# A change to a kernel

A Trainium2 kernel in raw Bass. Each change is traced through the code before it is run; then its result is given, and at the end why.

## The inputs

From the reference program:

~~~python
D_MODEL = 1024
BATCH = 1
SEQ = 256
DEPTH = 4
CHUNK = 64
N_MIXERS = 3
EPS = 1e-6
N_FOX = (DEPTH + 2) // 3
N_S5 = (DEPTH + 1) // 3
N_POOL = DEPTH // 3
FOX_HEADS = 16
FOX_HEAD_DIM = D_MODEL // FOX_HEADS
Q_BLOCK = 128
FOX_IN = 3 * D_MODEL + FOX_HEADS
FORGET_BIAS_CENTER = 3.0
S5_GROUP = 16
S5_GROUPS = D_MODEL // S5_GROUP
S5_STATE = 64
S5_DT_MIN = 1e-3
S5_DT_MAX = 1e-1
POOL_WINDOWS = (2, 4, 8, 16)
POOL_GROUPS = len(POOL_WINDOWS)
POOL_WIDTH = D_MODEL // POOL_GROUPS
D_FF = -(-8 * D_MODEL // (3 * 256)) * 256
F32 = jnp.float32
DEPTH_2 = 2
ROPE_BASE = 10000.0
LN_EPS = 1e-5
NEG = -1e30
RET_HEADS = 4
RET_DIM = 64
RET_W = RET_HEADS * RET_DIM
MLA_HEADS = 8
MLA_NOPE = 64
MLA_ROPE = 32
MLA_V = 64
MLA_Q_RANK = 256
MLA_KV_RANK = 128
MLA_W = MLA_HEADS * MLA_V
MLSTM_HEADS = 4
MLSTM_DIM = 64
MLSTM_W = MLSTM_HEADS * MLSTM_DIM
MLSTM_CONV = 4
MIX_W = RET_W + MLA_W + MLSTM_W
D_IN = sum(IN_SIZES)
D_FF_2 = 2816
N_EXPERTS = 8
TOP_K = 2
D_FF_EXPERT = 3584
def setup_inputs(seed=0):
    out = dict(first_inputs(seed))
    for name, value in second_inputs(seed + 1).items():
        if name != "x":
            out[name + "_2"] = value
    return out
def setup_inputs(seed=0):
    import zlib
    import numpy as np
    out = dict(_drawn_inputs(seed))
    spreads = {}
    factors = {'s5_a_re': 62.792,
     'pool_b': 7.781,
     'ret_gn_w_2': 28.514,
     'mla_q_norm_w_2': 8.0,
     'mla_kv_norm_w_2': 8.0,
     'mlstm_conv_b_2': 8.0,
     'mlstm_b_i_2': 8.0,
     'mlstm_gn_w_2': 8.0,
     'ln1_w_2': 3.332,
     'ln1_b_2': 3.355,
     'ln2_w_2': 3.801,
     'ln2_b_2': 3.406}
    for name, (base, spread) in spreads.items():
        noise = np.random.default_rng([zlib.crc32(name.encode()), seed]).standard_normal(out[name].shape)
        drawn = base * np.exp(spread * noise) if base else spread * noise
        out[name] = jnp.asarray(drawn.astype(out[name].dtype))
    for name, factor in factors.items():
        out[name] = (out[name] * factor).astype(out[name].dtype)
    return out
~~~

## The kernel

This version passes the check below. Parts that the changes do not touch are left out, as marked.

~~~python
from contextlib import ExitStack
import numpy as np
import concourse.bass as bass
from concourse import mybir
P = 128
S = 256
TT = S // P
D = 1024
KD = D // P
DEPTH1 = 4
N_HEADS = 16
HD = 64
D_FF = 2816
# ... lines 14 to 25 left out
NEG = -1e30
RING = 3
PROB_X = 23552
SLOT = 6144
FC = 256
NSUB = FC // P
CAP = 88
EW = 896
ET = EW // P
ET_A = 4
# ... lines 36 to 41 stand in the diff
ALU = mybir.AluOpType
ACT = mybir.ActivationFunctionType
F32 = mybir.dt.float32
BF16 = mybir.dt.bfloat16
# ... lines 46 to 49 left out
def constant_table():
# ... lines 51 to 56 left out
    chunk = np.where(q < (k // 64 + 1) * 64, 0.0, NEG)
    late["mla_mask"] = np.concatenate([chunk, np.zeros((P, P)), chunk], 1)
    up = np.where(q >= k, 0.0, NEG)
# ... lines 60 to 107 left out
    at, out, n = {}, [], 0
    for part in (early, late):
# ... lines 110 to 132 left out
        self.count = {}
# ... lines 134 to 140 left out
    def up(self, name, n=1):
        self.count[name] = self.count.get(name, 0) + n
        return self.value(name)
# ... lines 144 to 146 left out
        reg, adds, before, rounds = self.loops.pop()
# ... lines 148 to 159 left out
def build(nc, inp, table, out):
# ... lines 161 to 163 left out
    with ctx:
        def sb(name, shape, dt=F32):
            return ctx.enter_context(nc.sbuf_tensor(name, shape, dt))
        def sem(name):
            return ctx.enter_context(nc.semaphore(name))
        ring = sb("ring", [P, RING, SLOT])
# ... lines 170 to 177 left out
        arena = sb("arena", [P, ARENA])
# ... lines 179 to 184 left out
        ps = ctx.enter_context(nc.psum_tensor("ps", [P, 8, 512], F32))
# ... lines 186 to 217 left out
        v_rows = cv(TT, D)
# ... lines 219 to 221 left out
        cv = Carve()
        cv(TT, D)
        silu = cv(2, NSUB * S)
        hid = cv(2, NSUB * S)
# ... lines 226 to 237 stand in the diff
        v_g = cv(8, GPT, CK, C5)
        k_all = cv(8, CK, C5)
        uT = cv(8, S)
        b_zip = cv(C5 + G5 * 2 * C5)
        cv.at = 25616
        s5p = cv(12, G5)
        a_re, a_im, dt5, mag, phi_hi, phi_lo, k_re, k_im, t0, t1, t2, t3 = (s5p[:, i, :] for i in range(12))
# ... lines 245 to 273 left out
        rowv = arena[:, 15360:17408].rearrange("p (a n) -> p a n", a=2)
# ... lines 275 to 321 left out
        loaded = [sem(f"slot_loaded{i}") for i in range(RING)]
        released = [sem(f"slot_released{i}") for i in range(RING)]
# ... lines 324 to 328 left out
        x_part = sem("x_quarters_ready")
        z_ready = sem("normalised_rows_ready")
        norm_loaded = sem("norm_vectors_loaded")
        gate_scaled = sem("gate_scaled")
        t_ready = sem("weight_sums_ready")
# ... lines 334 to 340 stand in the diff
        full_dve = sem("psum_full_for_dve")
        drained_act = sem("act_drained_psum")
        drained_dve = sem("dve_drained_psum")
        act_to_dve = sem("act_result_for_dve")
        dve_to_act = sem("dve_result_for_act")
        dve_to_pe = sem("dve_result_for_pe")
        act_step = sem("act_step_done")
        dve_step = sem("dve_step_done")
        gate_full = sem("gate_full")
        up_full = sem("up_full")
        silu_ready = sem("silu_ready")
        hid_ready = sem("hidden_ready")
# ... lines 353 to 369 left out
        rows_loaded = sem("row_vectors_loaded")
# ... lines 371 to 378 left out
        MAGIC = 1.5 * 2.0 ** 23
        PI = 3.1415925
        TWO_PI_HI, TWO_PI_LO = 6.28125, 2 * np.pi - 6.28125
        block = ctx.enter_context(nc.Block())
# ... lines 383 to 390 stand in the diff
            use = [0]
            sp.dma_start(x[:, :, :], inp["x"][0].rearrange("(t p) d -> p t d", p=P)).then_inc(x_loaded, 16)
            sp.dma_start(const[:, :], table[:, 0:n_early]).then_inc(const_loaded, 16)
            def slot_free():
                slot = use[0] % RING
                use[0] += 1
                if use[0] > RING:
                    sp.wait_ge(released[slot], t.up(f"released{slot}"))
                return slot
            def piece(w, c0, n, kt=KD):
                slot = slot_free()
                dst = ring[:, slot, 0:kt * n].rearrange("p (k n) -> p k n", n=n)
                src = w.rearrange("(k p) n -> p k n", p=P)[:, :, c0:c0 + n]
                cuts = [0, (kt + 2) // 3, (2 * kt + 2) // 3, kt] if kt > 2 else None
                if cuts:
                    for a, b in zip(cuts, cuts[1:]):
                        sp.dma_start(dst[:, a:b], src[:, a:b]).then_inc(loaded[slot], 16)
                else:
                    third = n // 4
                    for a, b in ((0, third), (third, 2 * third), (2 * third, n)):
                        sp.dma_start(dst[:, :, a:b], src[:, :, a:b]).then_inc(loaded[slot], 16)
            def chunk(gate, up, down, f0):
                slot = slot_free()
                for i, w in enumerate((gate, up)):
                    sp.dma_start(ring[:, slot, i * 2048:(i + 1) * 2048].rearrange("p (k n) -> p k n", n=FC),
                                 w.rearrange("(k p) n -> p k n", p=P)[:, :, bass.ds(f0, FC)]).then_inc(loaded[slot], 16)
                sp.dma_start(ring[:, slot, 4096:6144].rearrange("p (s n) -> p s n", n=D),
                             down[bass.ds(f0, FC), :].rearrange("(s p) n -> p s n", p=P)).then_inc(loaded[slot], 16)
            def ffn(key):
# ... lines 420 to 425 stand in the diff
                piece(w, 2048, 512)
                for c0 in (0, D, 512, D + 512):
                    piece(w, c0, 512)
                for c0 in (0, 512):
                    piece(inp["fox_w_out"][j], c0, 512)
            def s5():
                piece(inp["s5_w_in"][0], 0, 512)
                piece(inp["s5_w_in"][0], 512, 512)
                sp.wait_ge(taps_done, 1)
                for c0 in (0, D, 512, D + 512):
                    piece(inp["s5_w_glu"][0], c0, 512)
            def pool():
                piece(inp["pool_w"][0].rearrange("g c d -> (g c) d"), 0, S)
# ... lines 439 to 449 stand in the diff
                    piece(w, c0, n)
                piece(inp["mla_w_uq_2"][l], 0, 768, kt=2)
                piece(inp["mla_w_ukv_2"][l], 0, D, kt=1)
# ... lines 453 to 459 stand in the diff
                    for slot in PIECE_SLOTS[j]:
                        sp.wait_ge(released[slot], t.count[f"released{slot}"] + 1)
                else:
                    sp.wait_ge(z_ready, 4 * TT)
            def expert_stretch(gate, up, down, f0, first):
                def place(j):
                    if first:
                        place_free(j)
                    else:
                        sp.wait_ge(ex_released[j], t.up(f"ex_released{j}"))
                for j, (w, kh) in enumerate(((gate, 0), (up, 0), (gate, 1), (up, 1))):
# ... lines 471 to 479 left out
                sp.dma_start(pieces[5][:, 0:2 * D].rearrange("p (s n) -> p s n", n=D),
                             down[bass.ds(f0 + ET_A * P, 2 * P), :].rearrange("(p s) n -> p s n", s=2)).then_inc(ex_loaded[5], 16)
                sp.dma_start(pieces[5][:, 2 * D:3 * D], down[bass.ds(f0 + (ET - 1) * P, P), :]).then_inc(ex_loaded[5], 16)
            def moe_pass(b):
                for e in range(N_EXP):
                    gate, up, down = (inp[k][0, e] for k in ("moe_w_gate_2", "moe_w_up_2", "moe_w_down_2"))
                    done = 0
                    if b == e == 0:
                        expert_stretch(gate, up, down, 0, True)
                        done = 1
# ... lines 490 to 494 left out
            sp.wait_ge(overflow_ready, 1)
# ... lines 496 to 499 left out
            sp.wait_ge(out_ready, 1)
            sp.dma_start(out[0, 0:P, :], x[:, 0, :]).then_inc(out_stored, 16)
            sp.wait_ge(out_stored, 32)
        @block.scalar
        def _(act):
# ... lines 505 to 525 left out
            def then(ins):
                ins.then_inc(act_step, 1)
                act.wait_ge(act_step, t.up("act_step"))
# ... lines 529 to 548 left out
            def ffn(beside=None, fast=True):
                for c in range(N_CH):
                    par = t.count.get("gate_full", 0) % 2
                    t.up("gate_full")
                    act.wait_ge(gate_scaled, t.up("gate_scaled"))
                    g = gu[:, par, 0, :] if fast else silu[:, par, :]
                    act.activation(g, g, ACT.Silu).then_inc(silu_ready, 1)
                    if beside:
                        beside(c)
# ... lines 558 to 688 left out
            def turned_z(base, w, b, l):
                for j in (0, 2):
# ... lines 691 to 695 left out
                    last = drain(ins)
                return last
            def hybrid(l):
# ... lines 699 to 766 left out
                for c in range(4):
                    name, dst = ("ret_gn_w_2", c) if c < 2 else ("mlstm_gn_w_2", 4 + c)
# ... lines 769 to 866 left out
        def _(pe):
            t = Tally()
            use = [0]
            holder = {}
            def take():
                slot = use[0] % RING
                use[0] += 1
                pe.wait_ge(loaded[slot], t.up(f"loaded{slot}", 48))
                return slot
            def claim(*banks):
                for b in banks:
                    if b in holder:
                        pe.wait_ge(*holder.pop(b))
            def to_act(ins, *banks):
                ins.then_inc(full_act, 1)
                tk = (drained_act, t.up("drained_act"))
# ... lines 883 to 885 left out
            def to_dve(ins, *banks):
                ins.then_inc(full_dve, 1)
                tk = (drained_dve, t.up("drained_dve"))
                for b in banks:
                    holder[b] = tk
                return tk
            done_with = []
            def release(slot):
                done_with.append(slot)
            def carry(ins):
                if done_with:
                    ins.then_inc(released[done_with.pop()], 1)
                return ins
            def to_x(ins, part, bank):
                ins.then_inc(full_dve, 1)
                holder[bank] = (x_part, 4 * t.count["ver"] - 7 + part)
# ... lines 902 to 912 left out
            def rows(o, lhs, i, w, c0, n, kt=KD, k0=0, waits=()):
                for k in range(kt):
                    for first, tk in waits:
                        if k == first:
                            pe.wait_ge(*tk)
# ... lines 918 to 938 left out
            def xT_ready(tks):
                for tk in tks[2:]:
                    pe.wait_ge(*tk)
# ... lines 942 to 954 left out
            def scale_cols(b):
                pe.wait_ge(dve_to_pe, t.up("dve_to_pe"))
                claim(b)
                return to_dve(pe.matmul(ps[:, b, 0:S], lhsT=cst("ones"), rhs=r_diag[:, :, :].rearrange("p i n -> p (i n)"),
                                        start=True, stop=True), b)
            def turn_z(base):
                tks = []
                for i in range(TT):
                    pe.wait_ge(z_ready, t.up("z_ready"))
                    for j in range(4):
                        claim(base + j)
                        for kk in range(2):
                            k = 2 * j + kk
                            ins = pe.transpose(ps[:, base + j, (kk * TT + i) * P:(kk * TT + i + 1) * P],
                                               x[:, i, k * P:(k + 1) * P], ident)
                            if k == i == 0:
                                carry(ins)
# ... lines 972 to 978 stand in the diff
                h_par = h_of(t.count["hid_ready"] % 2)
                w = ring[:, slot, 4096:6144].rearrange("p (s n) -> p s n", n=D)
                def one(s, i, h):
                    return pe.matmul(ps[:, 4 + 2 * i + h, :], lhsT=h_par[:, s * S + i * P:s * S + (i + 1) * P],
                                     rhs=w[:, s, h * 512:(h + 1) * 512], start=(c == s == 0),
                                     stop=(c == N_CH - 1 and s == NSUB - 1), skip_group_check=True)
                if c < N_CH - 1:
                    for s in range(NSUB):
                        for i in range(TT):
                            for h in range(2):
                                ins = one(s, i, h)
                    ins.then_inc(released[slot], 1)
                    return
                t.up("ver")
                for h in range(2):
# ... lines 994 to 1003 stand in the diff
                slots = []
                for c in range(N_CH + 1):
                    if c < N_CH:
                        if c >= 4:
                            pe.wait_ge(turned_kept, c - 3)
                        par = (t.up("chunk") - 1) % 2
                        slot = take()
                        slots.append(slot)
                        claim(2 * par, 2 * par + 1)
                        for half, full in ((0, gate_full), (1, up_full)):
                            w = ring[:, slot, half * 2048:(half + 1) * 2048].rearrange("p (k n) -> p k n", n=FC)
                            for s in range(NSUB):
                                ins = feats(ps[:, 2 * par + half, s * S:(s + 1) * S], w, s * P, P, xT,
                                            waits=waits if c == half == s == 0 else ())
                            ins.then_inc(full, 1)
                        if c == 0:
                            scale_cols(4)
                    if c >= 1:
                        pe.wait_ge(hid_ready, t.count["hid_ready"] + 1)
# ... lines 1023 to 1081 stand in the diff
                    slot, w = wslot(512)
                    for i in range(TT):
                        b = 2 * c + i
                        claim(b)
                        to_x(rows(ps[:, b, :], mixT, i, w, 0, 512, waits=waits if b == 0 else ()), b, b)
                    release(slot)
            def fox(j):
# ... lines 1089 to 1091 left out
                to_dve(feats(ps[0:16, 7, 0:S], w, 512, 16, xT, waits=[(0, waits[1]), (4, waits[3])]), 7)
# ... lines 1093 to 1124 left out
                pe.wait_ge(dve_to_pe, t.up("dve_to_pe"))
# ... lines 1126 to 1195 left out
            def s5():
                waits = raw_xT((0, 1, 2, 3))
                for c in range(2):
                    slot, w = wslot(512)
                    for m in range(4):
# ... lines 1201 to 1207 left out
                        if m % 2 == 1:
                            tk = to_dve(ins, b)
# ... lines 1210 to 1213 left out
                for j in range(GPT):
# ... lines 1215 to 1222 left out
                    if j % 2:
                        tk = (to_act, to_dve)[j // 2 % 2](ins, j // 2)
# ... lines 1225 to 1293 left out
            def pool():
# ... lines 1295 to 1298 left out
                for j in range(4):
                    claim(j)
                    mix = cst(f"pool{WINDOWS[j]}")
                    for kk in range(2):
                        k = 2 * j + kk
                        o = ps[:, j, kk * S:(kk + 1) * S]
                        ins = pe.matmul(o, lhsT=xn[:, 0, k * P:(k + 1) * P], rhs=mix[:, 0:S], start=True, stop=False,
                                        skip_group_check=True)
# ... lines 1307 to 1325 left out
            def attend(pairs, scores, v_of, ahead=None, behind=None, bank=lambda h: 6 + h % 2, of_pair=None):
                pt = {}
                for i in range(pairs + 3):
# ... lines 1329 to 1344 left out
                    if i >= 3:
# ... lines 1346 to 1356 left out
                        old_tk, tk = (tk if h else None), to_dve(ins, b)
# ... lines 1358 to 1378 left out
            def hybrid(l, waits):
# ... lines 1380 to 1385 left out
                tk = to_act(ins, 4, 5)
# ... lines 1387 to 1532 left out
                slots = [wslot(512) for _ in range(2)]
# ... lines 1534 to 1564 left out
            def moe_pass(nth):
# ... lines 1566 to 1590 left out
                def sweep(j, kh, b0, frees, full):
# ... lines 1592 to 1594 left out
                    for f in range(ET):
                        w_f = w_pairs[:, :, f // 2, f % 2] if f < ET - 1 else w[:, :, f * P:(f + 1) * P]
                        bank, c0 = b0 + f // ET_A, f % ET_A * CAP
# ... lines 1598 to 1605 left out
                def down(j, s0, n, frees):
                    pe.wait_ge(ex_loaded[j], t.up(f"ex_loaded{j}", EX_LOADS[j]))
                    pe.wait_ge(hid_ready, t.up("hid_ready"))
                    w = pieces[j].rearrange("p (s n) -> p s n", n=D)
                    for m in range(KD):
                        o = ps[:, 4 + m // 4, (m % 4) * CAP:(m % 4 + 1) * CAP]
                        for s in range(n):
                            for h in HALVES:
                                ins = pe.matmul(o[h], lhsT=w[:, s, m * P + h.start:m * P + h.stop],
                                                rhs=hid_e[:, (s0 + s) * CAP:(s0 + s + 1) * CAP], start=False, stop=False,
                                                skip_group_check=True)
                                if m == s == h.start == 0:
                                    ins.then_inc(ex_released[frees], 1)
                    return ins
# ... lines 1620 to 1633 left out
                with pe.Fori(0, N_EXP) as e:
# ... lines 1635 to 1640 left out
                    for b in (4, 5):
                        pe.matmul(ps[:, b, :], lhsT=zeros[0:1, 0:P], rhs=zeros[0:1, :], start=True, stop=False,
                                  skip_group_check=True)
# ... lines 1644 to 1688 left out
            pe.matmul(pos, lhsT=cst("before"), rhs=sel.rearrange("p i e -> p (i e)"), start=True, stop=False,
                      skip_group_check=True)
# ... lines 1691 to 1699 left out
        def _(dve):
            t = Tally()
            def then(ins):
                ins.then_inc(dve_step, 1)
                dve.wait_ge(dve_step, t.up("dve_step"))
# ... lines 1705 to 1707 left out
            def signal(which, n=1):
                signal_op().then_inc(which, n)
            def drain(ins):
                ins.then_inc(drained_dve, 1)
                return t.up("drained_dve")
            def full():
                dve.wait_ge(full_dve, t.up("full_dve"))
            def raw_xT(g, banks, sums=True):
                for j, b in enumerate(banks):
# ... lines 1717 to 1721 left out
                    if sums and j == 1:
                        dve.wait_ge(drained_dve, t.value("drained_dve"))
                        token_sums(early=True)
                if sums:
                    dve.wait_ge(drained_dve, t.value("drained_dve"))
                    token_sums(early=False)
            def token_sums(early):
                (a11, a12), (a21, a22) = xA
                tt = dve.tensor_tensor
                if early:
                    tt(S3, a11, a21, ALU.subtract).then_inc(s_ready, 1)
                    t.up("s_ready")
                    return
                for o, a, b, op in ((S1, a21, a22, ALU.add), (S2, S1, a11, ALU.subtract), (S4, a12, S2, ALU.subtract)):
                    tt(o, a, b, op).then_inc(s_ready, 1)
                    dve.wait_ge(s_ready, t.up("s_ready"))
            def weight_sums(c, nth):
                use = FAST_USE[nth] + c
                slot, par = use % RING, (N_CH * (nth + 1) + c) % 2
                dve.wait_ge(loaded[slot], 48 * (use // RING + 1))
                (b11, b12), (b21, b22) = blocks(slot)
                t3, t2, t4 = (t_sum[:, par, i] for i in range(3))
                tt = dve.tensor_tensor
                then(tt(t3, b22, b12, ALU.subtract))
                then(tt(b12, b12, b11, ALU.subtract))
# ... lines 1747 to 1752 stand in the diff
                for i in range(TT):
                    ins = dve.tensor_scalar(r_diag[:, i, :], ident, small[:, 6 + i:7 + i], None, ALU.mult)
                ins.then_inc(dve_to_pe, 1)
            def scale_cols(b):
                full()
                dve.wait_ge(drained_dve, drain(dve.tensor_copy(r_cols[:, :], ps[:, b, 0:S])))
# ... lines 1759 to 1769 left out
            def add_x(o, src, alpha):
                if alpha is None:
                    return dve.tensor_tensor(o, o, src, ALU.add)
                return dve.scalar_tensor_tensor(out=o, in0=o, scalar=alpha, in1=src, op0=ALU.mult, op1=ALU.add)
# ... lines 1774 to 1776 left out
            def add_down(alpha):
                for h in range(2):
                    for i in range(TT):
                        full()
                        ins = add_x(x[:, i, h * 512:(h + 1) * 512], ps[:, 4 + 2 * i + h, :], alpha)
                        if alpha is None:
                            ins.then_inc(x_part, 1)
                        else:
                            normalise(ins, i, h)
            def ffn_plain(beside):
                scale_cols(4)
                for c in range(N_CH):
                    par = t.count.get("up_full", 0) % 2
                    dve.wait_ge(gate_full, t.count.get("up_full", 0) + 1)
                    dve.tensor_tensor(two(silu[:, par, :]), two(ps[:, 2 * par, :]), r_two, ALU.mult).then_inc(gate_scaled, 1)
                    dve.wait_ge(up_full, t.up("up_full"))
                    then(dve.tensor_tensor(two(hid[:, par, :]), two(ps[:, 2 * par + 1, :]), r_two, ALU.mult))
                    dve.wait_ge(silu_ready, t.up("silu_ready"))
                    dve.tensor_tensor(hid[:, par, :], silu[:, par, :], hid[:, par, :], ALU.mult).then_inc(hid_ready, 1)
# ... lines 1796 to 1802 stand in the diff
                u2, u3, u4 = (u_sum[:, i] for i in range(3))
# ... lines 1804 to 1809 stand in the diff
                        weight_sums(1, nth)
                    dve.wait_ge(gate_full, t.count.get("up_full", 0) + 1)
                    then(dve.tensor_copy(u2, prod(bA, 0)))
                    tt(out(0, 0), u2, prod(bD, 0), ALU.add)
                    then(tt(u2, u2, prod(bA, 1), ALU.add))
                    dve.wait_ge(mid_full, t.up("mid_full"))
                    tt(u3, u2, prod(bB, 0), ALU.add)
                    then(tt(u4, u2, prod(bB, 1), ALU.add))
                    tt(out(1, 1), u3, prod(bB, 1), ALU.add)
                    dve.wait_ge(up_full, t.up("up_full"))
# ... lines 1820 to 1839 stand in the diff
                        full()
                        ins = add_x(x[:, i, c * 512:(c + 1) * 512], ps[:, banks[2 * c + i], :], alpha)
                        if alpha is None:
                            ins.then_inc(x_part, 1)
                        else:
                            normalise(ins, i, c)
            def fox(j):
# ... lines 1847 to 1852 left out
                dve.wait_ge(drained_dve, drain(ins))
# ... lines 1854 to 1869 left out
                dve.tensor_copy(negC[HD:HD + 16, :], negC[0:16, :]).then_inc(dve_to_pe, 1)
# ... lines 1871 to 2021 left out
            def s5():
# ... lines 2023 to 2096 left out
                for c in range(2):
                    for i in range(TT):
                        full()
                        dve.wait_ge(act_to_dve, t.up("act_to_dve"))
                        b = 4 * c + i
                        tt = dve.tensor_tensor
                        dve.wait_ge(drained_dve, drain(tt(glu[:, 2 * c + i, :], glu[:, 2 * c + i, :], ps[:, b, :], ALU.mult)))
                        xs = x[:, i, c * 512:(c + 1) * 512]
# ... lines 2105 to 2120 stand in the diff
                    dve.wait_ge(act_to_dve, t.up("act_to_dve"))
                    then(dve.reciprocal(small[:, 6 + i:7 + i], small[:, 4 + i:5 + i]))
                    dve.tensor_scalar(xn[:, i, :], x[:, i, :], small[:, 6 + i:7 + i], None, ALU.mult).then_inc(dve_to_pe, 1)
                for i in range(TT):
                    ins = dve.tensor_tensor(x[:, i, :], x[:, i, :], rowv[:, 0, :], ALU.add)
# ... lines 2126 to 2132 left out
                dve.wait_ge(drained_dve, t.value("drained_dve"))
                weight_sums(0, 1)
                mix_out(banks=(4, 5, 6, 7))
            dve.memset(zeros[:, :], 0.0).then_inc(hid_ready, 1)
# ... lines 2137 to 2143 left out
            dve.wait_ge(drained_dve, drain(dve.tensor_copy(vec[:, 0:VEC_TOTAL], ps[:, 7, 0:VEC_TOTAL])))
# ... lines 2145 to 2160 left out
            def normalise(ins, i, h):
                dve.wait_ge(drained_dve, drain(ins))
                then(dve.bn_stats(small[:, 36 + 12 * i + 6 * h:42 + 12 * i + 6 * h], x[:, i, h * 512:(h + 1) * 512]))
                if h:
                    dve.bn_aggr(small[:, 60 + 2 * i:62 + 2 * i], small[:, 36 + 12 * i:48 + 12 * i]).then_inc(dve_to_act, 1)
                    dve.wait_ge(act_to_dve, t.up("act_to_dve"))
                    then(dve.reciprocal(small[:, 6 + i:7 + i], small[:, 4 + i:5 + i]))
                    dve.tensor_scalar(x[:, i, :], x[:, i, :], small[:, 60 + 2 * i:61 + 2 * i], small[:, 6 + i:7 + i],
                                      ALU.subtract, ALU.mult).then_inc(z_ready, 1)
# ... lines 2170 to 2193 left out
                def then(ins):
                    ins.then_inc(late_step, 1)
                    dve.wait_ge(late_step, t.up("late_step"))
# ... lines 2197 to 2415 left out
            lg, mx, ixf, oh1, oh2, sel, gate, posm, wgt, dif = (route[:, i] for i in range(10))
# ... lines 2417 to 2455 left out
~~~

## The check

Each version is built for the chip and then run in the instruction-level simulator with its race detector on. The run must end, and the outputs must be finite and agree with the reference within bounds. A version can fail by a data race, a semaphore race, a deadlock, NaN or inf, wrong values, a read of memory that it has not written, or a refusal by the build. The simulator fills memory that was never written with NaN and refuses most reads of bytes that still belong to an earlier tile. The race detector takes semaphore waits and drains, with what follows from them, as order. Queue order serves between TensorE's matmuls and transposes, except in the row-tile case below; on another engine it does not order a compute instruction's write after an earlier compute instruction's read, whatever the distance. It also counts as data races, when nothing orders them, two engines on one PSUM bank and 32-partition quadrant, reads included; two matmuls from different row tiles of one tiling mode into one bank and quadrant; and two Pool instructions in which different Q7 cores both read or both write the same 16 partitions, the cores being counted from each operand's start partition. A wait on an engine's compute instruction covers its earlier compute instructions. Most reads of SBUF or PSUM bytes last written under another tensor's name are refused, padding included.

## Change 1, to the kernel above

~~~diff
--- before.py
+++ after.py
@@ -36,6 +36,11 @@
 ET_B = ET - ET_A
 NCK, CK = 32, 8
 ARENA = 26384
+N_CH = D_FF // FC
+DOWN_LOADS = [range(1)] + [range(a, a + 2) for a in range(1, N_CH, 2)]
+FFN_USE = N_CH + len(DOWN_LOADS)
+HID_SLOT = FFN_USE - 3
+POOL_USE = 8 + N_CH + 6 + FFN_USE
 LATE_AT = 17408
 HALVES = (slice(0, 64), slice(64, 128))
 PASSES = -(-S // CAP)
@@ -226,12 +231,25 @@
         gu = arena[:, cv.at - 4 * NSUB * S:cv.at].rearrange("p (a u n) -> p a u n", a=2, u=2)
         t_sum = cv(2, 3 * 2 * 4 * P).rearrange("p a (t u k n) -> p a t u k n", t=3, u=2, k=4)
         u_sum = cv(3, 2 * P).rearrange("p a (u n) -> p a u n", u=2)
+        t_flat = t_sum.rearrange("p a t u k n -> p a t (u k n)")
+        def h_sum(i, c, n=1):
+            g, k = c // 4, min(4, N_CH - c // 4 * 4)
+            at = 11008 + 12 * P * g + (k * i + c % 4) * P
+            return arena[:, at:at + n * P].rearrange("p (c n) -> p c n", n=P)
         s_sum = arena[:, 13312:15360].rearrange("p (a k n) -> p a k n", a=4, k=4)
         S1, S2, S3, S4 = (s_sum[:, i] for i in range(4))
         xA = [[xT[:, 4 * h:4 * h + 4, i * P:(i + 1) * P] for h in range(2)] for i in range(TT)]
         def blocks(slot):
             w = ring[:, slot, 0:4096].rearrange("p (u k n) -> p u k n", u=2, n=FC)
             return [[w[:, :, 4 * h:4 * h + 4, f * P:(f + 1) * P] for f in range(2)] for h in range(2)]
+        def kept(use0, c, n=1):
+            at = 4096 + c % 4 * NSUB * S
+            return ring[:, (use0 + HID_SLOT + c // 4) % RING, at:at + n * NSUB * S]
+        def down_blocks(slot, n):
+            w = ring[:, slot, 0:n * NSUB * D].rearrange("p (q s n) -> p q s n", q=n, s=NSUB)
+            return [[w[:, :, s, h * 512:(h + 1) * 512] for h in range(2)] for s in range(2)]
+        def down_sums_at(par, n):
+            return (t_flat[:, par, i, 0:512 * n].rearrange("p (q n) -> p q n", n=512) for i in range(3))
         cv = Carve()
         cv(2 * TT * D)
         wT = cv(8, GPT, P)
@@ -334,7 +352,13 @@
         s_ready = sem("token_sums_ready")
         mid_full = sem("middle_products_full")
         prods_read = sem("products_read")
-        FAST_USE = [25, 37, 56, 76]
+        FAST_USE = [8 + N_CH + 6]
+        for between in (1, 8, 9):
+            FAST_USE.append(FAST_USE[-1] + FFN_USE + between)
+        down_full = sem("down_products_full")
+        down_read = sem("down_products_read")
+        sums_used = sem("down_weight_sums_used")
+        h_ready = sem("hidden_sums_ready")
         def x_at(ver):
             return (x_part, 4 * (ver - 1)) if 2 <= ver <= 9 else (x_ready, 1 if ver == 1 else ver - 8)
         full_act = sem("psum_full_for_act")
@@ -383,8 +407,6 @@
         gu1 = inp["ffn_w_gate_up"]
         FFNS = {("a", i): (gu1[i, :, 0:D_FF], gu1[i, :, D_FF:2 * D_FF], inp["ffn_w_down"][i]) for i in range(DEPTH1)}
         FFNS["b"] = (inp["ffn_w_gate_2"][0], inp["ffn_w_up_2"][0], inp["ffn_w_down_2"][0])
-        N_CH = D_FF // FC
-        POOL_USE = 8 + N_CH + 6 + N_CH
         @block.sync
         def _(sp):
             t = Tally()
@@ -420,6 +442,21 @@
                 gate, up, down = FFNS[key]
                 for c in range(N_CH):
                     chunk(gate, up, down, c * FC)
+            def ffn_two(key):
+                gate, up, down = FFNS[key]
+                for c in range(N_CH):
+                    slot = slot_free()
+                    dst = ring[:, slot, 0:4096].rearrange("p (u k n) -> p u k n", u=2, n=FC)
+                    g, u = (w.rearrange("(k p) n -> p k n", p=P)[:, :, c * FC:(c + 1) * FC] for w in (gate, up))
+                    sp.dma_start(dst[:, 0], g).then_inc(loaded[slot], 16)
+                    for k in (0, 4):
+                        sp.dma_start(dst[:, 1, k:k + 4], u[:, k:k + 4]).then_inc(loaded[slot], 16)
+                for cs in DOWN_LOADS:
+                    slot, n = slot_free(), NSUB * len(cs)
+                    dst = ring[:, slot, 0:n * D].rearrange("p (s n) -> p s n", n=D)
+                    w = down[cs[0] * FC:(cs[0] + len(cs)) * FC, :].rearrange("(s p) n -> p s n", p=P)
+                    for a, b, lo, hi in ((0, n // 2, 0, D), (n // 2, n, 0, 512), (n // 2, n, 512, D)):
+                        sp.dma_start(dst[:, a:b, lo:hi], w[:, a:b, lo:hi]).then_inc(loaded[slot], 16)
             def fox(j):
                 w = inp["fox_w_in"][j]
                 piece(w, 2560, 528)
@@ -439,11 +476,11 @@
             fox(0)
             ffn(("a", 0))
             s5()
-            ffn(("a", 1))
+            ffn_two(("a", 1))
             pool()
-            ffn(("a", 2))
+            ffn_two(("a", 2))
             fox(1)
-            ffn(("a", 3))
+            ffn_two(("a", 3))
             def hybrid(l):
                 w = inp["w_in_2"][l]
                 for c0, n in ((0, 512), (512, 512), (1440, 512), (1952, 520), (1024, 416)):
@@ -453,7 +490,7 @@
                 for c0 in (0, 512):
                     piece(inp["w_out_2"][l], c0, 512)
             hybrid(0)
-            ffn("b")
+            ffn_two("b")
             hybrid(1)
             def place_free(j):
                 if j < N_PIECES - 1:
@@ -972,7 +1009,7 @@
                         if i == TT - 1:
                             tks.append((2 * j, (to_act if j % 2 == 0 else to_dve)(ins, base + j)))
                 return tks
-            def down(c, slot, h_of, plain=True):
+            def down(c, slot, h_of):
                 if c == 0:
                     claim(4, 5, 6, 7)
                 pe.wait_ge(hid_ready, t.up("hid_ready"))
@@ -994,10 +1031,7 @@
                     for i in range(TT):
                         for s in range(NSUB):
                             ins = one(s, i, h)
-                        if plain:
-                            to_x(ins, 2 * h + i, 4 + 2 * i + h)
-                        else:
-                            to_dve(ins, 4 + 2 * i + h)
+                        to_x(ins, 2 * h + i, 4 + 2 * i + h)
                 release(slot)
             def ffn_plain(tks, beside):
                 waits = [(0, tks[1]), (4, tks[3])]
@@ -1023,59 +1057,97 @@
                         beside(c)
                         down(c - 1, slots[c - 1], lambda par: hid[:, par, :])
             def ffn(w11, w12, w22, banks=(0, 2, 1, 3), plain=True):
-                bA, bB, bD, bC = banks
                 turn0 = t.count.get("s_ready", 0)
                 t.up("s_ready", 4)
-                slots = []
-                for c in range(N_CH + 1):
-                    if c < N_CH:
-                        par = (t.up("chunk") - 1) % 2
-                        n = t.up("fast") - 1
-                        slot = take()
-                        slots.append(slot)
-                        if c == 0:
-                            for tk in w11:
-                                pe.wait_ge(*tk)
-                        else:
-                            pe.wait_ge(prods_read, n)
-                        (b11, b12), (b21, b22) = blocks(slot)
-                        t3, t2, t4 = (t_sum[:, par, i] for i in range(3))
-                        (a11, a12), (a21, a22) = xA
-                        def product(bank, at, x_of, w_of):
-                            if c == 0 and at == 0:
-                                claim(bank)
-                            for u in range(2):
-                                o = ps[:, bank, at + u * P:at + (u + 1) * P]
-                                for k in range(4):
-                                    for h in HALVES:
-                                        ins = pe.matmul(o[h], lhsT=w_of[:, u, k, h], rhs=x_of[:, k, :], start=(k == 0),
-                                                        stop=(k == 3))
-                                        carry(ins)
-                            return ins
-                        product(bA, 0, a11, b11)
-                        for tk in w12 if c == 0 else ():
+                use0 = use[0]
+                fast0 = t.count.get("fast", 0)
+                sums0 = t.count.get("t_ready", 0)
+                hid0 = t.count["hid_ready"]
+                (a11, a12), (a21, a22) = xA
+                for c in range(N_CH):
+                    par = (t.up("chunk") - 1) % 2
+                    t.up("fast")
+                    slot = take()
+                    bA, bB, bD, bC = banks if c % 2 == 0 else (4, 5, 6, 7)
+                    if c == 0:
+                        for tk in w11:
                             pe.wait_ge(*tk)
-                        product(bD, 0, a12, b21)
-                        pe.wait_ge(t_ready, n + 1)
-                        if c == 0:
-                            pe.wait_ge(s_ready, turn0 + 1)
-                        product(bB, 0, S3, t3)
-                        for tk in w22 if c == 0 else ():
-                            pe.wait_ge(*tk)
-                        product(bC, 0, a22, t4)
-                        if c == 0:
-                            pe.wait_ge(s_ready, turn0 + 3)
-                        product(bA, 2 * P, S2, t2).then_inc(gate_full, 1)
-                        product(bB, 2 * P, S1, b12).then_inc(mid_full, 1)
-                        if c == 0:
-                            pe.wait_ge(s_ready, turn0 + 4)
-                        product(bC, 2 * P, S4, b22).then_inc(up_full, 1)
-                        if c == 0 and plain:
-                            scale_cols(4)
-                    if c >= 1:
-                        down(c - 1, slots[c - 1], lambda par: gu[:, par, 0, :], plain)
-                for b in banks:
-                    holder[b] = (prods_read, t.count["fast"])
+                    elif c >= 2:
+                        pe.wait_ge(prods_read, fast0 + c - 1)
+                    (b11, b12), (b21, b22) = blocks(slot)
+                    t3, t2, t4 = (t_sum[:, par, i] for i in range(3))
+                    def product(bank, at, x_of, w_of):
+                        if c < 2 and at == 0:
+                            claim(bank)
+                        for u in range(2):
+                            o = ps[:, bank, at + u * P:at + (u + 1) * P]
+                            for k in range(4):
+                                for h in HALVES:
+                                    ins = pe.matmul(o[h], lhsT=w_of[:, u, k, h], rhs=x_of[:, k, :], start=(k == 0),
+                                                    stop=(k == 3))
+                                    carry(ins)
+                        return ins
+                    product(bA, 0, a11, b11)
+                    for tk in w12 if c == 0 else ():
+                        pe.wait_ge(*tk)
+                    product(bD, 0, a12, b21)
+                    pe.wait_ge(t_ready, sums0 + c + 1)
+                    if c == 0:
+                        pe.wait_ge(s_ready, turn0 + 1)
+                    product(bB, 0, S3, t3)
+                    for tk in w22 if c == 0 else ():
+                        pe.wait_ge(*tk)
+                    product(bC, 0, a22, t4)
+                    if c == 0:
+                        pe.wait_ge(s_ready, turn0 + 3)
+                    product(bA, 2 * P, S2, t2).then_inc(gate_full, 1)
+                    product(bB, 2 * P, S1, b12).then_inc(mid_full, 1)
+                    if c == 0:
+                        pe.wait_ge(s_ready, turn0 + 4)
+                    product(bC, 2 * P, S4, b22).then_inc(up_full, 1)
+                    release(slot)
+                    if c == 0 and plain:
+                        scale_cols(7)
+                order = ((3, 5), (4, 4), (5, 6), (1, 0), (2, 1), (6, 2), (7, 3))
+                drained0 = t.count["drained_dve"]
+                last_order = ((1, 0), (2, 1), (6, 2), (7, 3), (4, 4), (3, 5), (5, 6))
+                for n, cs in enumerate(DOWN_LOADS):
+                    last = n == len(DOWN_LOADS) - 1
+                    slot = take()
+                    (b11, b12), (b21, b22) = down_blocks(slot, len(cs))
+                    t3, t2, t4 = down_sums_at((t.count["chunk"] + N_CH + n) % 2, len(cs))
+                    pe.wait_ge(hid_ready, hid0 + cs[-1] + 1)
+                    pe.wait_ge(h_ready, t.count.get("h_ready", 0) + cs[-1] // 4 + 1)
+                    pe.wait_ge(t_ready, sums0 + N_CH + n + 1)
+                    if n == 0:
+                        pe.wait_ge(prods_read, fast0 + N_CH - 1)
+                    for which, bank in last_order if last else order:
+                        if n == 0 and bank == 0:
+                            pe.wait_ge(prods_read, fast0 + N_CH)
+                        for q, c in enumerate(cs):
+                            h = kept(use0, c).rearrange("p (f i n) -> p f i n", f=2, i=2)
+                            lhs, rhs = {1: (h[:, 0, 0], b11), 2: (h[:, 1, 0], b21), 3: (h_sum(2, c)[:, 0], b22),
+                                        4: (h[:, 1, 1], t4), 5: (h_sum(0, c)[:, 0], b12), 6: (h_sum(1, c)[:, 0], t2),
+                                        7: (h[:, 0, 1], t3)}[which]
+                            ins = carry(pe.matmul(ps[:, bank, :], lhsT=lhs, rhs=rhs[:, q, :], start=(n == 0),
+                                                  stop=(last and q == len(cs) - 1), skip_group_check=True))
+                        if last:
+                            ins.then_inc(down_full, 1)
+                            if which in (2, 4, 5):
+                                part = {2: 0, 4: 1, 5: 3}[which]
+                                holder[bank] = (x_part, 4 * t.count["ver"] - 3 + part) if plain else (drained_dve, drained0 + part + 1)
+                            else:
+                                holder[bank] = (down_read, t.up("down_read"))
+                    release(slot)
+                    if not last:
+                        ins.then_inc(sums_used, 1)
+                t.up("h_ready", 3)
+                t.up("t_ready", FFN_USE)
+                t.up("hid_ready", N_CH)
+                t.up("ver")
+                if not plain:
+                    t.up("drained_dve", 4)
+                holder[7] = (prods_read, t.count["fast"])
             def mix_out(waits):
                 t.up("ver")
                 for c in range(2):
@@ -1747,6 +1819,30 @@
                 then(tt(t2, b22, b12, ALU.subtract))
                 ins = tt(t4, b21, t2, ALU.subtract)
                 ins.then_inc(t_ready, 1)
+            def down_sums(n, nth):
+                use, cs = FAST_USE[nth] + N_CH + n, DOWN_LOADS[n]
+                slot = use % RING
+                dve.wait_ge(loaded[slot], 48 * (use // RING + 1))
+                if n >= 2:
+                    dve.wait_ge(sums_used, t.count.get("sums_used", 0) + n - 1)
+                (b11, b12), (b21, b22) = down_blocks(slot, len(cs))
+                t3, t2, t4 = down_sums_at((N_CH * (nth + 1) + 9 + n) % 2, len(cs))
+                tt = dve.tensor_tensor
+                then(tt(t3, b22, b12, ALU.subtract))
+                then(tt(b12, b12, b11, ALU.subtract))
+                then(tt(t2, b22, b12, ALU.subtract))
+                tt(t4, b21, t2, ALU.subtract).then_inc(t_ready, 1)
+            def hidden_sums(g, nth):
+                n = min(4, N_CH - 4 * g)
+                dve.wait_ge(hid_ready, 1 + N_CH * (nth + 1) + 4 * g + n)
+                h = kept(FAST_USE[nth], 4 * g, n).rearrange("p (c f i n) -> p c f i n", c=n, f=2, i=2)
+                h11, h12, h21, h22 = h[:, :, 0, 0], h[:, :, 1, 0], h[:, :, 0, 1], h[:, :, 1, 1]
+                s1, s2, s4 = (h_sum(i, 4 * g, n) for i in range(3))
+                tt = dve.tensor_tensor
+                then(tt(s1, h21, h22, ALU.add))
+                tt(h21, h11, h21, ALU.subtract)
+                then(tt(s2, s1, h11, ALU.subtract))
+                tt(s4, h12, s2, ALU.subtract).then_inc(h_ready, 1)
             def scale_diag():
                 dve.wait_ge(act_to_dve, t.up("act_to_dve"))
                 then(dve.reciprocal(small[:, 6:8], small[:, 4:6]))
@@ -1796,7 +1892,6 @@
                     beside(c)
                 add_down(None)
             def ffn(nth, alpha=None, beside=None, banks=(0, 2, 1, 3)):
-                bA, bB, bD, bC = banks
                 tt = dve.tensor_tensor
                 def prod(bank, n):
                     return ps[:, bank, 2 * P * n:2 * P * (n + 1)].rearrange("p (u n) -> p u n", u=2)
@@ -1804,6 +1899,7 @@
                 for c in range(N_CH):
                     par = t.count.get("up_full", 0) % 2
                     g, u = gu[:, par, 0, :], gu[:, par, 1, :]
+                    bA, bB, bD, bC = banks if c % 2 == 0 else (4, 5, 6, 7)
                     def out(f, i):
                         return gu[:, par, :, f * S + i * P:f * S + (i + 1) * P]
                     if c == 0:
@@ -1820,20 +1916,62 @@
                     tt(out(1, 0), u4, prod(bC, 1), ALU.add)
                     tt(out(0, 1), u3, prod(bC, 0), ALU.add).then_inc(prods_read, 1)
                     dve.wait_ge(prods_read, t.up("prods_read"))
-                    if 0 < c < N_CH - 1:
-                        weight_sums(c + 1, nth)
+                    if c == 0 and alpha is None:
+                        scale_cols(7)
+                    if c + 2 < N_CH:
+                        weight_sums(c + 2, nth)
+                    else:
+                        down_sums(c + 2 - N_CH, nth)
                     if alpha is None:
-                        if c == 0:
-                            scale_cols(4)
                         tt(two(g), two(g), r_two, ALU.mult).then_inc(gate_scaled, 1)
                         then(tt(two(u), two(u), r_two, ALU.mult))
                     else:
                         signal(gate_scaled, 1)
                     dve.wait_ge(silu_ready, t.up("silu_ready"))
-                    tt(g, g, u, ALU.mult).then_inc(hid_ready, 1)
-                    if beside:
-                        beside(c)
-                add_down(alpha)
+                    tt(kept(FAST_USE[nth], c), g, u, ALU.mult).then_inc(hid_ready, 1)
+                    if c == 5:
+                        hidden_sums(0, nth)
+                for g in (1, 2):
+                    hidden_sums(g, nth)
+                for n in range(2, len(DOWN_LOADS)):
+                    down_sums(n, nth)
+                t.up("sums_used", len(DOWN_LOADS) - 1)
+                if beside:
+                    beside()
+                add_products(alpha)
+            def add_products(alpha):
+                tt = dve.tensor_tensor
+                v2, v3 = (gu[:, 0, i, :] for i in range(2))
+                quarter = [[x[:, i, h * 512:(h + 1) * 512] for h in range(2)] for i in range(TT)]
+                def product_full():
+                    dve.wait_ge(down_full, t.up("down_full"))
+                def done(ins, i, h):
+                    if alpha is None:
+                        ins.then_inc(x_part, 1)
+                    else:
+                        normalise(ins, i, h)
+                def read(ins):
+                    ins.then_inc(down_read, 1)
+                    dve.wait_ge(down_read, t.up("down_read"))
+                product_full()
+                read(dve.tensor_copy(v2, ps[:, 0, :]))
+                then(add_x(quarter[0][0], v2, alpha))
+                product_full()
+                done(tt(quarter[0][0], quarter[0][0], ps[:, 1, :], ALU.add), 0, 0)
+                product_full()
+                read(tt(v2, v2, ps[:, 2, :], ALU.add))
+                then(add_x(quarter[0][1], v2, alpha))
+                product_full()
+                read(tt(v3, v2, ps[:, 3, :], ALU.add))
+                then(add_x(quarter[1][0], v3, alpha))
+                then(add_x(quarter[1][1], v3, alpha))
+                product_full()
+                done(tt(quarter[1][0], quarter[1][0], ps[:, 4, :], ALU.add), 1, 0)
+                product_full()
+                read(tt(quarter[0][1], quarter[0][1], ps[:, 5, :], ALU.add))
+                product_full()
+                done(tt(quarter[0][1], quarter[0][1], ps[:, 6, :], ALU.add), 0, 1)
+                done(tt(quarter[1][1], quarter[1][1], ps[:, 6, :], ALU.add), 1, 1)
             def mix_out(alpha=None, banks=(0, 1, 2, 3)):
                 for c in range(2):
                     for i in range(TT):
@@ -2105,16 +2243,15 @@
                         tt(xs, xs, glu[:, 2 * c + i, :], ALU.add).then_inc(x_part, 1)
                     if c == 0:
                         weight_sums(0, 0)
-            def pool_weights(c):
-                if c == N_CH - 1:
-                    dve.wait_ge(rows_loaded, t.up("rows_loaded", 32))
-                    slot, uses = POOL_USE % RING, POOL_USE // RING + 1
-                    dve.wait_ge(loaded[slot], 48 * uses)
-                    w = ring[:, slot, 0:2048].rearrange("p (g k n) -> p g k n", g=4, k=2)
-                    by_group = rowv[:, 1, :].rearrange("p (g n) -> p g n", g=4).unsqueeze(2).to_broadcast([P, 4, 2, S])
-                    then(dve.tensor_tensor(w, w, by_group, ALU.mult))
-                    then(dve.tensor_tensor(rowv[:, 0, :], rowv[:, 0, :], rowv[:, 1, :], ALU.mult))
-                    signal(dve_to_pe, 1)
+            def pool_weights():
+                dve.wait_ge(rows_loaded, t.up("rows_loaded", 32))
+                slot, uses = POOL_USE % RING, POOL_USE // RING + 1
+                dve.wait_ge(loaded[slot], 48 * uses)
+                w = ring[:, slot, 0:2048].rearrange("p (g k n) -> p g k n", g=4, k=2)
+                by_group = rowv[:, 1, :].rearrange("p (g n) -> p g n", g=4).unsqueeze(2).to_broadcast([P, 4, 2, S])
+                then(dve.tensor_tensor(w, w, by_group, ALU.mult))
+                then(dve.tensor_tensor(rowv[:, 0, :], rowv[:, 0, :], rowv[:, 1, :], ALU.mult))
+                signal(dve_to_pe, 1)
             def pool():
                 dve.wait_ge(late_loaded, 16)
                 for i in range(TT):
~~~

### Trace

1. The diff in order.
 - Constants: `N_CH` 11, `DOWN_LOADS` six ranges ([0],[1,2],[3,4],[5,6],[7,8],[9,10]), `FFN_USE` 17, `HID_SLOT` 14, `POOL_USE` 42.
 - Helpers: `t_flat`, `h_sum` (arena from 11008), `kept` (ring columns 4096:6144), `down_blocks`, `down_sums_at`.
 - `FAST_USE` recomputed; semaphores `down_full`, `down_read`, `sums_used`, `h_ready` added.
 - Sync queue: `ffn_two` loads 11 gate/up slots, then 6 down slots, and replaces `ffn` for four FFNs.
 - TensorE: `down` loses `plain`; `ffn` alternates banks `banks`/(4,5,6,7), then forms seven down products in banks 0 to 6.
 - VectorE: `down_sums`, `hidden_sums`, `add_products` added; `ffn` looks two chunks ahead; `pool_weights` takes no argument and runs once.

2. Do the ring use numbers agree? fox uses 1+1+4+2 = 8 slots, plain ffn 11, s5 2+4 = 6, so `FAST_USE[0]` = 25. Adding 17 gives pool at 42, which is `POOL_USE`. Then 43, 43+17+8 = 68, and 68+17+9 = 94 (hybrid: 5+1+1+2 = 9). Each use has three DMAs, 48, matching `take` and `48 * (use // RING + 1)`. Closed.

3. Can a DMA overwrite `kept`? Gate/up fills 0:4096, a down pair 4·1024 = 4096, so columns 4096 and up are untouched inside the FFN. The next mixer's first piece may be 528·8 = 4224 wide: fox(1) is use 60, slot 0. For `use0` 43, group 0 sits in slot 57%3 = 0 and is last read at down load n=2 (chunks 3,4). Use 60 waits for the release of use 57, which is n=3. Group 1 (chunks 4 to 7) is last read at n=4, released with use0+15; group 2 at n=5, with use0+16. Closed.

4. Arena: `silu`, `hid` and `gu` end at 4096, `t_sum` takes 6144 (to 10240), `u_sum` 768 (to 11008). `h_sum` group 0 is 11008:12544, group 1 to 14080, group 2 to 15232. Groups 1 and 2 overlap `s_sum` (13312:15360), but `hidden_sums(1)` follows the loop, after `dve.wait_ge(up_full, ...)` for chunk 10, so TensorE has finished with `S1`..`S4`. `rowv` starts at 15360. Closed for the printed users.

5. Algebra of the down product. `h11,h12,h21,h22` are (f,i) = (0,0),(1,0),(0,1),(1,1). s1 = h21+h22, h21 becomes h11−h21, s2 = s1−h11, s4 = h12−s2. The weights give t3 = b22−b12, b12 becomes b12−b11, t2 = b22−b12', t4 = b21−t2. `add_products` forms q00 = P1+P2, q01 = P1+P6+P3+P5, q10 = P1+P6+P7+P4, q11 = P1+P6+P7+P5. That is the Winograd form with the sign of t4 absorbed. `last_order` finishes 1,2,6,7,4,3,5, the order in which VectorE takes `down_full`. Correct as algebra.

6. Same-engine order in `add_products`: each reuse of `v2` or a quarter follows `then` or `read`, which wait. `down_read` is reached by banks 0, 2, 3, 5 in that order on both engines. For the others, `4 * ver - 3 + part` before `t.up("ver")` equals `to_x`'s `4 * ver - 7 + part` after it. Closed.

7. PSUM during the chunks: chunk c≥2 waits `prods_read` ≥ fast0+c−1, meaning chunk c−2 has been read. Down load n=0 waits for fast0+10 before banks 5, 4, 6 (chunk 9 had banks 4 to 7) and for fast0+11 before bank 0. `scale_cols(7)` leaves a holder that chunk 1 claims at `product(bC, 0, ...)`. Closed.

8. Releases: chunk c's slot is carried by the next product matmul. VectorE's `weight_sums(c + 2)` needs the slot of use c−1, which chunk c's first matmul has freed. No cycle here. `pool_weights` needs use 42, freed by the release of use 39 (n=3), carried on n=4's first matmul. That matmul needs `t_ready` from `down_sums(4)`, issued before `beside()`. Closed.

9. Which half of `t_sum` holds a down load's sums? VectorE uses `(N_CH * (nth + 1) + 9 + n) % 2`; TensorE uses `(t.count["chunk"] + N_CH + n) % 2`. TensorE's "chunk" count is 11 after `ffn_plain`. Chunk c of the first fast FFN takes `(t.up("chunk") - 1) % 2` = (11+c)%2, the same as `weight_sums`' `(N_CH * (nth + 1) + c) % 2`. After that loop it is 22.

10. With numbers, nth=0:
 - n=0: VectorE (11+9+0)%2 = 0; TensorE (22+11+0)%2 = 1.
 - n=1: VectorE 21%2 = 1; TensorE 34%2 = 0.
 - n=5: VectorE 25%2 = 1; TensorE 38%2 = 0.
 The count already includes the finished chunks, so the extra odd `N_CH` flips the half. For general nth the two expressions differ by 33−20 = 13, odd, so all four FFNs are affected. Left-out lines could only shift "chunk" by an even amount, since the chunk products of the passing kernel need the same parity.

11. Does some wait still order the accesses? At n=0 TensorE waits for `hid_ready` hid0+1, `h_ready` +1, `t_ready` sums0+12 and `prods_read` fast0+10, then runs product 3 and product 4, `4: (h[:, 1, 1], t4)`, from half 1. VectorE, at c=10, runs `down_sums(1, 0)` after chunk 10's products; it waits for `loaded` of use 37 and skips the `sums_used` wait because n < 2. It writes t3, t2, t4 into half 1. `t_ready` 12 comes from `down_sums(0)`, before these writes, and VectorE waits for nothing on TensorE's n=0 matmuls. Use 37 reuses the slot of use 34 (chunk 9), released by a chunk 10 matmul, so that load gives no order either. The same columns 0:512 of half 1 are read and written with nothing between.

12. Later loads repeat it: `down_sums(2)` waits `sums_used` ≥ 1 (n=0 finished) and writes half 0, while TensorE's n=1 reads half 0. The `sums_used` wait protects the half that TensorE did not read. No data dependency closes this; the Trainium skill's overview calls unsynchronised access by two engines to one memory a real hazard.

13. Values would also be wrong: n=0 multiplies the last chunk's gate/up sums, or a partly written n=1 sum, instead of its own. No NaN is expected, since half 1 has been written by earlier chunks. No hang follows, because the counts (`t_ready` 17, `h_ready` 3, `sums_used` 5) balance.

14. Ranking: the unordered VectorE write and TensorE read of `t_sum` half 1 is met in the first fast FFN on every schedule, before any output can be compared. Wrong values would come only at the end. The forecast is a data race on `t_sum`, caused by the parity in `down_sums_at((t.count["chunk"] + N_CH + n) % 2, len(cs))`.

Verdict before the run: it fails with a data race (chance of passing: 4 in 100).

### Result

The version failed with a data race.

~~~text
RaceCondition: Single-core race (core 0)
WRITE(arena) without proper synchronization with prior op READ(arena) which is PE instruction #2766, but this WRITE is only synchronized with PE instructions through #2759.
Prior Instruction I-6453 :  PE Matmult out=[dt.float32@ps_set+1536:[[4096, 128], [1, 512]]] in=[dt.float32@arena_set+7168:[[26384, 128], [1, 512]], dt.float32@ring_set+4224:[[18432, 128], [1, 128]]] start_tensor_calc=True stop_tensor_calc=False tile_size=(128, 128) tile_position=(0, 0)  update:S[down_weight_sums_used]++1
Current Instruction I-14922 : DVE TensorTensor wait:S[slot_loaded1]>=624 out=[dt.float32@arena_set+7168:[[26384, 128], [1, 1024]]] in=[dt.float32@ring_set+7680:[[18432, 128], [2048, 2], [1, 512]], dt.float32@ring_set+6656:[[18432, 128], [2048, 2], [1, 512]]] op=AluOpType.subtract  update:S[dve_step_done]++1
~~~

## Trying a fix

Steps 9 to 11 found this fault. Arena 7168 starts half 1 of `t_sum`; slot 1 at 624 is use 37, the second down load, whose `t3` VectorE writes while Matmult #2766, the last of the first load, reads there. TensorE's added `N_CH` must go.

~~~diff
--- before.py
+++ after.py
@@ -1116,5 +1116,5 @@
                     slot = take()
                     (b11, b12), (b21, b22) = down_blocks(slot, len(cs))
-                    t3, t2, t4 = down_sums_at((t.count["chunk"] + N_CH + n) % 2, len(cs))
+                    t3, t2, t4 = down_sums_at((t.count["chunk"] + n) % 2, len(cs))
                     pe.wait_ge(hid_ready, hid0 + cs[-1] + 1)
                     pe.wait_ge(h_ready, t.count.get("h_ready", 0) + cs[-1] // 4 + 1)
~~~

After the chunks the count is 11(nth+2), so TensorE now takes the parity of 11(nth+1)+11+n, equal to VectorE's 11(nth+1)+9+n. Loads 0 and 1 reuse the halves of chunks 9 and 10, already covered by `up_full`; from load 2 on `sums_used` covers load n-2. No count or space changes. The remaining risk is a second fault in the left-out callers: other banks, users of the `h_sum` columns, or the new `beside()`. Chance of passing: 75 in 100.

The patched version passed the check.

The passing run confirms that both engines now name one half for every down load, and that no second fault shows in this check; the patched version was not run on a chip. The patch cures the fault: TensorE reads other bytes, and no wait is added. It gives up no overlap and no part of the change. Flipping VectorE's half instead would not do, because at chunk 9 load 0's sums would then overwrite the half that holds chunk 10's. The left-out callers the forecast doubted raised no fault.

## Why change 1 failed

Two engines that share a double buffer must pick its half by expressions of equal parity, because each wait guards the half that VectorE's numbering gives. This follows from the code. Before the change both engines numbered the chunks alike, and VectorE had waited for a chunk's `up_full` before its half was written again. A chip would be harmed: even without overlap TensorE multiplies by the wrong sums, and the Trainium skill's overview calls unsynchronised access to one memory a real hazard.

The trace in hindsight. The forecast was right, and by the reported cause. Steps 10 and 11 decided it, and they hold.

Step 9 takes the count of 11 after `ffn_plain` partly from left-out lines; the reported address settles that parity. Step 12's repetition at later loads follows from the same arithmetic, but the failing run stopped before it; the patched version does not have it. Step 13's wrong values were not observed. The pass of the patched version supports the closings of steps 2 to 8, whose lines it keeps.

To carry over. When a double buffer's producer and consumer compute the half by separate expressions, put real counts into both at the first trip, noting whether a running count already includes the finished loop, and check that the reuse wait guards the half actually read.
